# A change to a kernel

A Trainium2 kernel in Tile. Each change is traced through the code before it is run; then its result is given, and at the end why.

## The inputs

From the reference program:

~~~python
D_MODEL = 1024
BATCH = 1
SEQ = 1024
DEPTH = 2
GRID_W = 64
CTX_LEN = 256
EPS = 1e-6
F_GROUPS = 4
F_GROUP_DIM = D_MODEL // 16
F_WIDTH = F_GROUPS * F_GROUP_DIM
M_HEADS = 4
M_HEAD_DIM = 3 * D_MODEL // 32
M_WIDTH = M_HEADS * M_HEAD_DIM
M_CHUNK = 64
K_CONV = 5
A_HEADS = 4
A_NOPE = 64
A_ROPE = 32
A_V = 3 * D_MODEL // 32
A_WIDTH = A_HEADS * A_V
Q_LORA = D_MODEL // 4
KV_LORA = D_MODEL // 8
Q_BLOCK = 128
ROPE_THETA = 10000.0
MLP_HIDDEN = 4 * D_MODEL
IN_WIDTHS = (F_WIDTH, M_WIDTH, M_WIDTH, M_WIDTH, M_WIDTH, 4 * M_HEADS, Q_LORA, KV_LORA, A_ROPE)
IN_WIDTH = F_WIDTH + 4 * M_WIDTH + 4 * M_HEADS + Q_LORA + KV_LORA + A_ROPE
MIX_WIDTH = F_WIDTH + M_WIDTH + A_WIDTH
kernel_name = "hybrid_fourier_mlstm_mla_dit_block"
_drawn_inputs = setup_inputs
def setup_inputs(seed: int = 0) -> dict:
    key = jax.random.key(seed)
    ks = jax.random.split(key, 24)
    nrm = lambda k, shape, s: jax.random.normal(k, shape, jnp.float32) * s
    gain = lambda k, shape: 1.0 + 0.02 * jax.random.normal(k, shape, jnp.float32)
    f_bias = jnp.linspace(3.0, 6.0, M_HEADS, dtype=jnp.float32)
    z = jnp.zeros((M_HEADS,), jnp.float32)
    gate_base = jnp.concatenate([z, f_bias, z, f_bias])
    return {
        "x": nrm(ks[0], (BATCH, SEQ, D_MODEL), 1.0),
        "c": nrm(ks[1], (BATCH, D_MODEL), 1.0),
        "ctx": nrm(ks[2], (BATCH, CTX_LEN, D_MODEL), 1.0),
        "c_ctx": nrm(ks[3], (D_MODEL,), 1.0),
        "w_mod": nrm(ks[4], (DEPTH, D_MODEL, 6 * D_MODEL), 0.5 * D_MODEL ** -0.5),
        "b_mod": nrm(ks[5], (DEPTH, 6 * D_MODEL), 0.01),
        "g_norm1": gain(ks[6], (DEPTH, D_MODEL)),
        "g_norm2": gain(ks[7], (DEPTH, D_MODEL)),
        "w_in": nrm(ks[8], (DEPTH, D_MODEL, IN_WIDTH), D_MODEL ** -0.5),
        "b_gates": gate_base[None, :] + nrm(ks[9], (DEPTH, 4 * M_HEADS), 0.1),
        "conv_qk": nrm(ks[10], (DEPTH, K_CONV, 2 * M_WIDTH), K_CONV ** -0.5),
        "g_mlstm": gain(ks[11], (DEPTH, M_WIDTH)),
        "g_q_norm": gain(ks[12], (DEPTH, Q_LORA)),
        "g_kv_norm": gain(ks[13], (DEPTH, KV_LORA)),
        "w_uq": nrm(ks[14], (DEPTH, Q_LORA, A_HEADS * (A_NOPE + A_ROPE)), Q_LORA ** -0.5),
        "w_ukv": nrm(ks[15], (DEPTH, KV_LORA, A_HEADS * (A_NOPE + A_V)), KV_LORA ** -0.5),
        "w_out": nrm(ks[16], (DEPTH, MIX_WIDTH, D_MODEL), MIX_WIDTH ** -0.5),
        "w_up": nrm(ks[17], (DEPTH, D_MODEL, MLP_HIDDEN), D_MODEL ** -0.5),
        "w_down": nrm(ks[18], (DEPTH, MLP_HIDDEN, D_MODEL), MLP_HIDDEN ** -0.5),
        "g_final": gain(ks[19], (D_MODEL,)),
    }
def setup_inputs(seed=0):
    import zlib
    import numpy as np
    out = dict(_drawn_inputs(seed))
    spreads = {}
    factors = {'ctx': 3.681,
     'g_norm1': 8.0,
     'g_norm2': 4.488,
     'g_mlstm': 8.0,
     'g_q_norm': 8.0,
     'g_kv_norm': 8.0,
     'g_final': 2.858}
    for name, (base, spread) in spreads.items():
        noise = np.random.default_rng([zlib.crc32(name.encode()), seed]).standard_normal(out[name].shape)
        drawn = base * np.exp(spread * noise) if base else spread * noise
        out[name] = __import__('jax').numpy.asarray(drawn.astype(out[name].dtype))
    for name, factor in factors.items():
        out[name] = (out[name] * factor).astype(out[name].dtype)
    return out
~~~

## The kernel

This version passes the check below. Parts that the changes do not touch are left out, as marked.

~~~python
import concourse.bass as bass
import concourse.tile as tile
from concourse import mybir
F32 = mybir.dt.float32
F32R = mybir.dt.float32r
I32 = mybir.dt.int32
AF = mybir.ActivationFunctionType
ALU = mybir.AluOpType
AX = mybir.AxisListType
PSUM = bass.MemoryType.PSUM
D = 1024
NL = 1024
NCX = 256
NT = NL + NCX
EPS = 1e-6
HID = 4096
BLK = [(0, 512, 0), (512, 512, 0), (1024, 256, 1)]
V_C, V_BM, V_G1, V_G2, V_GF, V_CV, V_GM, V_GQ, V_GK, V_BG = 0, 16, 112, 128, 144, 152, 212, 218, 222, 224
NV = 226
C_ID, C_CC, C_SS, C_MK, C_AR, C_RP, C_AC = 0, 128, 256, 384, 640, 1152, 2176
# ... lines 21 to 26 stand in the diff
    def nm(s):
        uid[0] += 1
        return f"{s}_{uid[0]}"
    seen, alias = {}, {}
    def T(pool, shape, dt=F32, tag=None, **kw):
        if tag in alias:
            tag, kw = alias[tag], {}
            if isinstance(tag, tuple):
                pool, tag = tag
        assert kw == seen.setdefault((id(pool), tag), kw) or not kw, tag
        kw = seen[(id(pool), tag)]
        return pool.tile(list(shape), dt, tag=tag, name=nm(tag), **kw)
    keep = []
    class Pools:
        def __init__(self):
            self.l = []
        def __call__(self, name, bufs=1, side="left", space=None):
            kw = dict(name=nm(name), bufs=bufs, reuse_waits="tile")
            if space is not None:
                kw["space"] = space
            else:
                kw["side"] = side
            cm = tc.tile_pool(**kw)
            p = cm.__enter__()
            keep.append(p)
            self.l.append(cm)
            return p
        def close(self):
            for cm in reversed(self.l):
                cm.__exit__(None, None, None)
            self.l = []
    V, S, G, PE = nc.vector, nc.scalar, nc.gpsimd, nc.tensor
    def f32(ap):
        return ap.bitcast(F32)
    dram = Pools()
    dp = dram("dram", space=bass.MemoryType.DRAM)
    def DT(name, shape):
        return T(dp, shape, F32, tag=name)
    cpool = Pools()
    cst = cpool("const")
    ident = T(cst, [128, 128], tag="cst")
    nc.sync.dma_start(ident, A["cst"][:, :128])
    vec = T(cst, [128, NV], tag="vec")
    nc.sync.dma_start(vec, A["vec"])
    ones = T(cst, [128, 128], tag="ones")
    V.memset(ones, 1.0)
    modT = [T(cst, [128, 2, 48], tag=f"mod{l}") for l in range(2)]
# ... lines 74 to 80 stand in the diff
    V.memset(kcol[:, 1:2], 2.282174203884313)
    def mm3(ps, lh, ll, rh, rl, first, last):
        PE.matmul(ps, lh, rh, start=first, stop=False)
        PE.matmul(ps, lh, rl, start=False, stop=False)
        PE.matmul(ps, ll, rh, start=False, stop=last)
    def split(dst, src, hi=None, lo=None):
        (hi or S).activation(dst[0], src, AF.Copy) if (hi is None or hi is S) else hi.tensor_copy(dst[0], src)
        (lo or G).tensor_tensor(dst[1], src, f32(dst[0]), ALU.subtract)
    ring = None
    NRING = 10
    wcnt = [0, 9]
    def wunit(src):
        f = T(ring, [128, 512], tag="wf", bufs=3)
        nc.sync.dma_start(f, src)
        r = T(ring, [128, 2, 512], F32R, tag="wr", bufs=NRING)
        wcnt[0] += 1
        split((r[:, 0], r[:, 1]), f, lo=V if wcnt[0] < wcnt[1] and wcnt[0] % 2 else G)
        return r
    def rstd_small(y, v, n, pool, rows=128):
        hv = T(pool, [128, 16], tag="rs_h")[:rows, :n]
        V.tensor_scalar(hv, v, -0.5, None, ALU.mult)
        V.tensor_scalar(y.bitcast(I32), v.bitcast(I32), -0.5, 1597463007.0, ALU.mult, ALU.add)
        t = T(pool, [128, 16], tag="rs_t")[:rows, :n]
        for _ in range(3):
# ... lines 105 to 116 stand in the diff
        rstd_small(y[:, :nt], v[:, :nt], nt, pool)
        dg = T(pool, [128, 512], tag="rb_d")
        pb = T(psp, [128, 512], tag=tag)
        for t in range(nt):
            sl = slice(t * 128, (t + 1) * 128)
            V.tensor_scalar(dg[:, sl], ident, y[:, t:t + 1], None, ALU.mult)
            PE.matmul(pb[:, sl], ones, dg[:, sl], start=True, stop=True)
        return pb
    xs = [DT(f"xs{b}", [128, 8, BLK[b][1]]) for b in range(3)]
    dq = DT("dq", [384, NT])
    dk = DT("dk", [384, NT])
    dv = DT("dv", [NT, 768])
    du = DT("du", [256, NT])
    dg_ = DT("dgt", [16, NT])
# ... lines 131 to 136 left out
    dW = DT("dW", [104, 128])
    dy = DT("dy", [1024, NT])
    dC = DT("dC", [2, 10, 96, 388])
    dsm = DT("dsm", [4, 3, 512])
    drc = DT("drc", [4, 3, 512])
# ... lines 142 to 148 stand in the diff
                yield
        sb = T(pool, [4, 512], tag="gvs")
        V.tensor_copy(sb, ps[:4, :])
        p2 = T(psp[1], [128, 512], tag=tags[1])
        for i in range(4):
            PE.matmul(p2[:, 2 * i:2 * i + 2], sb[:, i * 128:(i + 1) * 128], sel, start=True, stop=True)
        V.tensor_tensor(
            modT[l][:, :, c * 4:(c + 1) * 4],
            p2[:, 0:8].rearrange("p (j w) -> p w j", w=2),
            vec[:, V_BM + 48 * l + 4 * c:V_BM + 48 * l + 4 * c + 4].unsqueeze(1).to_broadcast([128, 2, 4]),
            ALU.add)
        if c == 3:
            make_G(l, 0)
# ... lines 162 to 167 stand in the diff
    def pull(g, n):
        for _ in range(n):
            try:
                next(g)
            except StopIteration:
                return False
        return True
    def make_G(l, i):
        for w in range(2):
# ... lines 177 to 189 stand in the diff
        for k in range(8):
            t = T(pool, [128, 512], tag="md_t")[:, :n]
            V.scalar_tensor_tensor(t, xt[:, k, :], Gm[l][i][:, w, k:k + 1], R[:, :n], ALU.mult, ALU.mult)
            sh = modT[l][:, w, 24 * i + k:24 * i + k + 1]
            if k % 2 == 0:
                S.activation(h[:, 0, k, :], t, AF.Identity, bias=sh)
                V.scalar_tensor_tensor(h[:, 1, k, :], t, sh, f32(h[:, 0, k, :]), ALU.add, ALU.subtract)
            else:
                S.activation(t, t, AF.Identity, bias=sh)
                split((h[:, 0, k, :], h[:, 1, k, :]), t)
    big = {}
    def open_ring(sd):
        nonlocal ring
        ring = Pools()
        rp = ring("ring", side=sd)
        closer, ring = ring, rp
        return closer
    def open_big(sd, b):
        p = Pools()
        big[b] = p("big", side=sd)
        return p
    def h_tile(b):
        return T(big[b], [128, 2, 8, BLK[b][1]], F32R, tag=f"A{b}")
    side = "right"
    other = "left"
    rings = [open_big(side, 0), open_big(side, 2), open_ring(side), open_big(side, 1)]
    hT = [h_tile(b) for b in range(3)]
    def open_ip(sd):
        p = Pools()
# ... lines 219 to 226 stand in the diff
    xp = st("xp", side=other)
    xT = [T(xp, [128, 8, BLK[b][1]], tag=f"x{b}") for b in range(3)]
    ss = [T(xp, [128, BLK[b][1]], tag=f"ss{b}") for b in range(3)]
    wk = st("startup", side=other)
    seen[(id(wk), "sm")] = dict(bufs=3)
    seen[(id(wk), "gw")] = dict(bufs=6)
    alias["md_t"] = alias["rb_d"] = "sm"
    alias["sq"] = "gw"
    def in_psum():
        p = Pools()
        return p, p("psm", bufs=4, space=PSUM), p("pst", bufs=2, space=PSUM), p("psg", bufs=2, space=PSUM)
    ipp, psm, pst, psg = in_psum()
    gt = T(wk, [128, 16], tag="sm")
# ... lines 240 to 247 stand in the diff
        if b:
            S.copy(xT[b][:, :, 0:1], modT[0][:, 0, 0:8].unsqueeze(2))
        for q in range(4):
            nc.sync.dma_start(xT[b][:, 2 * q:2 * q + 2], A["x"][:, 2 * q:2 * q + 2, t0:t0 + n])
        for k in range(8):
            if k:
                sq = T(wk, [128, 512], tag="sq")
            dst = sq if k else ss[b]
            S.activation(dst[:, :n], xT[b][:, k], AF.Square)
            if k:
                V.tensor_tensor(ss[b][:, :n], ss[b][:, :n], sq[:, :n], ALU.add)
        if b == 0:
            R = rstd_bcast(ss[b], n, D, wk, pst, "t")
# ... lines 261 to 278 left out
    gv = gemv([(0, c) for c in range(4)], ipwk, (psg, pst), ("gv", "t"), load=wunit0)
# ... lines 280 to 292 left out
    for l in range(2):
        last = l == 1
        ctx_all = not last
        ap_ = Pools()
        if l:
            side, other = other, side
            ip, ipwk = open_ip(side)
        wk = ipwk
        prep = ap_("prep", side=other)
        krw = T(prep, [128, NT], tag="krw")
        ckn = T(prep, [128, 2, NT], F32R, tag="ckn")
        cqn = T(prep, [128, 2, 2, NT], F32R, tag="cqn")
        aT = T(prep, [128, 104], tag="aT")
        wkT = T(prep, [128, 104], tag="wkT")
        flT = T(prep, [128, 104], tag="flT")
        decb = T(prep, [96, 80], tag="decb")
        wq = T(prep, [128, 2, 1024], F32R, tag="wq")
# ... lines 310 to 319 stand in the diff
            for k in range(8):
                w_ = r[k // 2]
                mm3(ps[:, :n], w_[:, 0, k % 2, sl], w_[:, 1, k % 2, sl], hT[b][:, 0, k, :], hT[b][:, 1, k, :], k == 0, k == 7)
            return ps
        todo = [6, 0, 1, 5, 4, 3, 7, 8]
        ahead = [unit(l, 2) if l else unit0]
        def fetch():
# ... lines 327 to 334 stand in the diff
        cv = Pools()
        cvp = cv("cv", side=other)
# ... lines 337 to 343 stand in the diff
            if len(tiles) > 1:
                pair = T(cvp, [128, 1286], tag=("rb", "ac")[nlow // 2 % 2])
            for j in range(len(tiles)):
                ps = fm(r, tiles[j], b)
                o = pair[:, 512 * j:512 * j + 512] if len(tiles) > 1 else T(wk, [128, 512], tag="ev")
                S.copy(o[:, :n], ps[:, :n])
                raw.append(o)
                accum_ss(s2, o[:, :n], j, wk, n)
            R = rstd_bcast(s2, n, 128 * len(tiles), wk, pst, "t")
            for j, o in enumerate(raw):
                V.scalar_tensor_tensor(o[:, :n], o[:, :n], g[:, j:j + 1], R[:, :n], ALU.mult, ALU.mult)
                split((dst[:, 0, j, t0:t0 + n], dst[:, 1, j, t0:t0 + n]), o[:, :n], lo=V)
# ... lines 356 to 362 stand in the diff
                    mm3(ps[:, :256], hT[b][:, 0, k, sl], hT[b][:, 1, k, sl], r[k // 2][:, 0, k % 2, :], r[k // 2][:, 1, k % 2, :], k == 0, k == 7)
                rows = slice(t0 + t * 128, t0 + (t + 1) * 128)
                nv = (256, 128, 0)[u]
                o = T(wk, [128, 256], tag="vo")
                if nv:
                    S.copy(o[:, :nv], ps[:, :nv])
                if nv < 256:
                    S.activation(o[:, nv:], ps[:, nv:256], AF.Tanh, scale=0.5)
                nc.sync.dma_start(dv[rows, u * 256:(u + 1) * 256], o)
        r = unit_()
        r1 = unit_(False)
        for b in range(3):
            t0, n, w = BLK[b]
            if b < 2 or ctx_all:
                for i in range(2):
                    ps = fm(r, i, b)
                    o = T(wk, [128, 512], tag="ev")
                    S.copy(o[:, :n], ps[:, :n])
# ... lines 381 to 386 stand in the diff
            t0, n, w = BLK[b]
            ps = fm(r, 0, b)
            gst = T(wk, [16, 512], tag="gst")
            S.activation(gst[:, :n], ps[:16, :n], AF.Identity, bias=vec[:16, V_BG + l:V_BG + l + 1])
            nc.sync.dma_start(dg_[:, t0:t0 + n], gst[:, :n])
            S.copy(krw[64:128, t0:t0 + n], ps[64:128, :n])
            lownorm(r, (1,), b, vec[:, V_GK + l:V_GK + l + 1], ckn.unsqueeze(2))
            if b < 2 or ctx_all:
                lownorm(r1, (0, 1), b, vec[:, V_GQ + 2 * l:V_GQ + 2 * l + 2], cqn)
        fetch()
        gpp = Pools()
        gp = gpp("gp", side=other)
# ... lines 399 to 407 left out
        S.activation(ab, ab, AF.Exp, scale=-1.0)
# ... lines 409 to 465 left out
        nc.sync.dma_start(decb, ddc.partition_broadcast(96) if False else ddc.to_broadcast([96, 80]))
# ... lines 467 to 469 left out
        S.activation(wi, cm, AF.Exp, bias=mc[:, 0:1], scale=-1.0)
        nc.sync.dma_start(dW, wi)
        wkr = T(gp, [104, 128], tag="lf")
        S.activation(wkr, a_, AF.Exp, bias=mc[:, 1:2])
        V.tensor_tensor(cm, cm, bt, ALU.add)
        S.activation(cm, cm, AF.Exp, bias=kcol[:104, 1:2], scale=-1.0)
        for w_, src, n0 in ((wq, A["w_uq"][l], 1024), (wkv, A["w_ukv"][l], 640)):
            for c0 in range(0, n0, 512):
                c1 = min(n0, c0 + 512)
# ... lines 479 to 484 stand in the diff
                r = unit_()
                if ti == 0:
                    for src, dst in ((a_, aT), (wkr, wkT), (cm, flT)):
                        ps = T(pst, [128, 512], tag="t")
                        PE.transpose(ps[:, :104], src, ident[:104, :104])
                        V.tensor_copy(dst, ps[:, :104])
            dst = (dq, dk)[ti // 3]
            cx = ctx_all or ti >= 3
            W = 1286 if cx else 1028
            i = ti % 3
            if True:
                rb = T(cvp, [128, 1286], tag="rb")
                G.memset(rb[:, 0:2], 0.0)
                G.memset(rb[:, 1026:1028], 0.0)
                if cx:
                    G.memset(rb[:, 1284:1286], 0.0)
                for b in range(3 if cx else 2):
                    t0, n, w = BLK[b]
                    ps = fm(r, ti % 2, b)
                    o0 = 2 + t0 + 2 * w
                    S.activation(rb[:, o0:o0 + n], ps[:, :n], AF.Copy, scale=0.5)
                ac = T(cvp, [128, 1286], tag="ac")
                W4 = W - 4
                wv = cvh[:, ti * 5:ti * 5 + 5]
                V.tensor_scalar(ac[:, :W4], rb[:, :W4], wv[:, 0:1], None, ALU.mult)
                for k in range(1, 5):
                    V.scalar_tensor_tensor(ac[:, :W4], rb[:, k:k + W4], wv[:, k:k + 1], ac[:, :W4], ALU.mult, ALU.add)
                S.activation(rb[:, :W4], ac[:, :W4], AF.Tanh)
                V.scalar_tensor_tensor(ac[:, :W4], rb[:, :W4], 1.0, ac[:, :W4], ALU.add, ALU.mult)
                rows = slice(i * 128, (i + 1) * 128)
# ... lines 515 to 521 stand in the diff
            v_tiles(r, 1, b)
# ... lines 523 to 528 stand in the diff
        ipp.close()
        alias.clear()
        for p_ in reversed(rings):
            p_.close()
        border = (0, 2, 1) if ctx_all else (0, 1)
        blocks = [(h, qb) for h in range(4) for qb in border]
        nb = len(border)
        xpp0 = Pools()
        xp0 = xpp0("x0", side=side)
        mx = Pools()
# ... lines 539 to 547 stand in the diff
            return slice(ci * 128, (ci + 1) * 128)
        def fourier(fo):
            tb = T(fo, [128, 4, 2, 2, 256], F32R, tag="tb")
            for i in range(4):
                nc.gpsimd.dma_start(tb[:, i], A["dft"][:, i])
            cc = T(fo, [128, 2, 128], tag="cc")
            nc.sync.dma_start(cc, A["cst"][:, C_CC:C_CC + 256].rearrange("p (d t) -> p d t", d=2))
            acol = T(fo, [128, 2], F32R, tag="acol")
            nc.gpsimd.dma_start(acol, A["cst"][:, C_AC:C_AC + 2])
            ar = tb[0:1, 3, 0, 0, :]
            nn = NT if ctx_all else NL
            CC, SS = cc[:, 0], cc[:, 1]
            for i in range(2):
                sl = slice(i * 128, (i + 1) * 128)
# ... lines 562 to 565 left out
                for (o, N, scl) in ((0, NL, 1.0), (NL, NCX, 2.0))[:2 if ctx_all else 1]:
# ... lines 567 to 604 left out
                    for q in range(2):
                        pa = T(psL, [128, 512], tag="l")
                        for e in ((1, 0) if lat else (0,)):
                            nt = 2 if lat else 1
# ... lines 609 to 620 left out
                    pa, pb = pp
# ... lines 622 to 633 left out
                    pc = T(psL, [128, 512], tag="l")
                    nt = 2 if lat else 1
# ... lines 636 to 643 left out
        def mlstm(mlp_):
# ... lines 645 to 654 left out
            for p in range(9):
                for d in range(2):
# ... lines 657 to 666 left out
                    wv = T(mlp_, [128, 4, 128], tag="Mb", bufs=2)
                    G.tensor_tensor(wv[:, :, :97], vc, wcol.unsqueeze(2).to_broadcast([128, 4, 97]), ALU.mult)
                    pc = T(psL, [128, 512], tag="l")
# ... lines 670 to 758 left out
        scale = 96.0 ** -0.5
        rope = T(kp, [128, NL], tag="rope")
        nc.sync.dma_start(rope[64:128], A["cst"][64:128, C_RP:C_RP + NL])
        KT = [T(xp0, [128, 4096], F32R, tag="x0")[:97, :2 * NT].rearrange("p (l t) -> p l t", l=2), T(kp, [97, 2, NT], F32R, tag="KT")]
        Vt = [T(atp, [128, 2, 2, 2, 97], F32R, tag=f"Vt{i}") for i in range(5)]
        Qs, Pr = {}, {}
        def k_rope():
# ... lines 766 to 771 left out
            for b in range(3):
                t0, n, w = BLK[b]
# ... lines 774 to 791 left out
        def k_piece(h, b):
            t0, n, w = BLK[b]
# ... lines 794 to 797 left out
            K = KT[h % 2]
            split((K[0:64, 0, tt], K[0:64, 1, tt]), ps[:64, :n], lo=V)
        def q_piece(h, b):
            t0, n, w = BLK[b]
            tt = slice(t0, t0 + n)
            Q = T(kp, [97, 2, 512], F32R, tag="Q", bufs=3)
            ps = T(psM, [128, 512], tag="m")
            for k in range(2):
                cols = slice(512 * k + 128 * h, 512 * k + 128 * h + 128)
                mm3(ps[:, :n], wq[:, 0, cols], wq[:, 1, cols], cqn[:, 0, k, tt], cqn[:, 1, k, tt], k == 0, k == 1)
            qf = T(kp, [96, 512], tag="qf")
            if w == 0:
                S.copy(qf[:64, :n], ps[:64, :n])
                q1 = T(kp, [96, 512], tag="q1")
                V.tensor_tensor(qf[64:96, :n], ps[64:96, :n], rope[64:96, tt], ALU.mult)
                V.tensor_tensor(q1[64:96, :n], ps[96:128, :n], rope[96:128, tt], ALU.mult)
                V.tensor_tensor(qf[64:96, :n], qf[64:96, :n], q1[64:96, :n], ALU.add)
            else:
# ... lines 816 to 844 stand in the diff
            nqt = nq // 128
            ya = T(atp, [97, 512], tag="ya", bufs=2)
            S.copy(ya[:, :nq], po[:97, :nq])
            nc.sync.dma_start(dsm[h, qb:qb + 1, :nq], ya[96:97, :nq])
            rc = T(atp, [128, 4], tag="rc", bufs=2)
            nc.sync.dma_start(rc[:, :nqt], dsm[h, qb, :nq].rearrange("(c p) -> p c", p=128))
            V.reciprocal(rc[:, :nqt], rc[:, :nqt])
            nc.sync.dma_start(drc[h, qb, :nq].rearrange("(c p) -> p c", p=128), rc[:, :nqt])
            Rb = T(atp, [96, 512], tag="Rb", bufs=2)
            nc.sync.dma_start(Rb[:, :nq], drc[h, qb:qb + 1, :nq].to_broadcast([96, nq]))
            G.tensor_tensor(ya[:96, :nq], ya[:96, :nq], Rb[:, :nq], ALU.mult)
            nc.sync.dma_start(dy[640 + 96 * h:736 + 96 * h, tt], ya[:96, :nq])
        xT, ss, yT, wo = [None] * 3, [None] * 3, [None] * 3, []
# ... lines 858 to 863 left out
        def load_y(b):
            t0, n, w = BLK[b]
            yT[b] = h_tile(b)
            for k in range(8):
                yf = T(wk, [128, 512], tag=("yf", "yf2")[k % 2])
                nc.sync.dma_start(yf[:, :n], dy[k * 128:(k + 1) * 128, t0:t0 + n])
                split((yT[b][:, 0, k], yT[b][:, 1, k]), yf[:, :n], lo=V)
        def out_tile(j, b):
            t0, n, w = BLK[b]
            r = wo[j]
            xo = T(wk, [128, 512], tag="xo", bufs=2)
            nc.sync.dma_start(xo[:, :n], xs[b][:, j] if l else A["x"][:, j, t0:t0 + n])
            ps = T(psm, [128, 512], tag="mm")
            for k in range(8):
                mm3(ps[:, :n], r[k // 4][:, 0, k % 4], r[k // 4][:, 1, k % 4], yT[b][:, 0, k], yT[b][:, 1, k], k == 0, k == 7)
            V.scalar_tensor_tensor(xT[b][:, j], ps[:, :n], modT[l][:, w, 16 + j:17 + j], xo[:, :n], ALU.mult, ALU.add)
            accum_ss(ss[b], xT[b][:, j], j, wk, n)
# ... lines 881 to 890 left out
        tot = sum(steps[:-1])
        def side_work():
            nonlocal fq, mlq
            if mlq is not None:
                quota["m"] += quota["rm"]
                while quota["m"] >= 1:
                    quota["m"] -= 1
                    if not pull(gm_, 1):
                        mlq.close()
                        mlq = None
                        fq = Pools()
                        quota["g"] = fourier(fq("fo", side=other))
                        break
            elif quota["g"] is not None:
                quota["f"] += quota["rf"]
                while quota["f"] >= 1:
                    quota["f"] -= 1
                    if not pull(quota["g"], 1):
                        quota["g"] = None
# ... lines 910 to 916 stand in the diff
            bg = []
            if qb == 0:
                for b in border[1:]:
                    bg += prepare(h, b)
            elif qb == 1 and h < 3:
                bg = [lambda b=b: k_piece(h + 1, b) for b in range(3)] + prepare(h + 1, 0)
            lastb = bi == len(blocks) - 1
            if lastb:
                while mlq is not None or quota["g"] is not None:
# ... lines 926 to 931 left out
                wk = atp
                pm0 = Pools()
                psm = pm0("psm0", bufs=2, space=PSUM)
                x_tiles(xp0, (0,))
            Q, K = Qs[h, qb], KT[h % 2]
            po = T(psV, [128, 512], tag="v")
            nbg = len(bg)
            for i, kt in enumerate(kts):
# ... lines 940 to 942 left out
                S.activation(pf[:, :nq], ps[:, :nq], AF.Exp, scale=scale)
                PT = T(atp, [128, 2, 512], F32R, tag="PT", bufs=5)
                split((PT[:, 0, :nq], PT[:, 1, :nq]), pf[:, :nq], lo=(V, G, G)[kt % 3])
                v = Vt[kt // 2]
                mm3(po[:97, :nq], v[:, 0, kt % 2, h % 2], v[:, 1, kt % 2, h % 2], PT[:, 0, :nq], PT[:, 1, :nq], i == 0, i == len(kts) - 1)
                if h == 1 and qb == 1 and kt % 2:
# ... lines 949 to 952 left out
                    side_work()
                elif i == 0:
                    wo.append(wtile(A["w_out"][l, 0]))
                    for b in border[:-1]:
# ... lines 957 to 965 stand in the diff
        rings.append(open_big(other, 1))
# ... lines 967 to 975 stand in the diff
            if b == 1:
                load_y(b)
            for j in range(5):
                out_tile(j, b)
        for j in range(5, 8):
            wo.append(wtile(A["w_out"][l, j]))
        h2 = []
        for b in range(nb):
            for j in range(5, 8):
                out_tile(j, b)
# ... lines 986 to 996 stand in the diff
        NG = HID // 256
        ss = [T(xp if b else xp0, [128, BLK[b][1]], tag=f"ss{b}") for b in range(nb)]
        def up_block(wu, b):
            n = BLK[b][1]
            res = []
            for g in range(2):
                ps = T(psu, [128, 512], tag="u")
                for k in range(8):
                    mm3(ps[:, :n], wu[g][k // 4][:, 0, k % 4], wu[g][k // 4][:, 1, k % 4], h2[b][:, 0, k], h2[b][:, 1, k], k == 0, k == 7)
                rr = T(wk, [128, 512], tag="rr", bufs=2)
                S.activation(rr[:, :n], ps[:, :n], AF.Relu)
                V.scalar_tensor_tensor(rr[:, :n], ps[:, :n], 0.0, rr[:, :n], ALU.max, ALU.mult)
                a = T(wk, [128, 2, 512], F32R, tag="a", bufs=6)
# ... lines 1010 to 1016 stand in the diff
            for j in range(8):
                ps = T(psd, [128, 512], tag="d")
                sl = slice(j % 4 * 128, (j % 4 + 1) * 128)
                for i in range(2):
                    wd_ = wd[i][j // 4]
                    mm3(ps[:, :n], wd_[:, 0, sl], wd_[:, 1, sl], a[i][:, 0, cs_], a[i][:, 1, cs_], i == 0, i == 1)
# ... lines 1023 to 1041 stand in the diff
                    late.pop()()
                late.append(lambda: mod_next(b))
        late = []
        def mod_next(b):
# ... lines 1046 to 1059 stand in the diff
                    (down_block if pend[3] < NG - 1 else last_down)(*pend)
                pend = (wd, b, a, g)
        pull(gv, 1000)
        last_down(*pend)
        if late:
            late.pop()()
        mp.close()
        alias.clear()
        xpp.close()
        xpp0.close()
    for p_ in reversed(rings):
        p_.close()
    cpool.close()
    dram.close()
def host_arrays(inputs):
# ... lines 1075 to 1081 stand in the diff
    cols = [np.concatenate([R(1792, 1808), np.resize(R(1792, 1808), 48), kr, partner(kr), R(2064, 2192)]), R(1808, 2064)]
    cols += [R(a, a + 256) for a in (0, 256, 512, 768, 1024, 1280, 1536)]
    w = g["w_in"].reshape(2, 8, 128, -1).transpose(0, 2, 1, 3)
    A["w_in"] = np.ascontiguousarray(np.stack([w[..., i] for i in cols], axis=1))
    qi = []
    for h in range(4):
        b = np.arange(96 * h, 96 * h + 96)
        qi += [b, partner(b[64:])]
    w = g["w_uq"].reshape(2, 2, 128, 384).transpose(0, 2, 1, 3)[..., np.concatenate(qi)]
    A["w_uq"] = np.ascontiguousarray(w.reshape(2, 128, 1024))
    ki = [R(160 * h, 160 * h + 64) for h in range(4)] + [R(160 * h + 64, 160 * h + 160) for h in range(4)]
    A["w_ukv"] = np.ascontiguousarray(g["w_ukv"][..., np.concatenate(ki)])
    A["w_out"] = np.ascontiguousarray(g["w_out"].reshape(2, 8, 128, 8, 128).transpose(0, 3, 2, 1, 4).reshape(2, 8, 128, 1024))
    A["w_up"] = np.ascontiguousarray(g["w_up"].reshape(2, 8, 128, 32, 128).transpose(0, 3, 2, 1, 4).reshape(2, 32, 128, 1024))
# ... lines 1096 to 1137 left out
def make(A, dbg=None):
# ... lines 1139 to 1147 left out
def kernel(**inputs):
    from concourse.bass_utils import run_bass_kernel_spmd
    A = host_arrays(inputs)
# ... lines 1151 to 1154 left out
~~~

## The check

Each version is built for the chip and then run in the instruction-level simulator with its race detector on. The run must end, and the outputs must be finite and agree with the reference within bounds. A version can fail by a data race, a semaphore race, a deadlock, NaN or inf, wrong values, a read of memory that it has not written, or a refusal by the build. The simulator fills memory that was never written with NaN and refuses most reads of bytes that still belong to an earlier tile. Tile gives a tile its slot at its first write; tiles of one tag take their slots in the order in which the code first writes them, while other ready work may be reordered; a deadlock over slots is found when the kernel is built.

## Change 1, to the kernel above

~~~diff
--- before.py
+++ after.py
@@ -21,6 +21,14 @@
 NCST = 2178
 BIG = 1e30
 RM = 0.7
+GR = (2, 0, 1, 1)
+RF = 0.18
+LT = (3,)
+PK0 = (1, 2, 4, 5, 7)
+PK1 = (1, 3, 5, 7)
+PK2 = ()
+SE0, SE1 = 0, 1
+ORD = (-2, -1, 0, 1, 0, 2, 1, 2)
 def build(tc, A, out, dbg=None):
     nc = tc.nc
     uid = [0]
@@ -74,7 +82,6 @@
     Gm = [[T(cst, [128, 2, 8], tag=f"G{l}{i}") for i in range(2)] for l in range(2)]
     gmh = T(cst, [128, 6], tag="gmh")
     V.tensor_scalar(gmh, vec[:, V_GM:V_GM + 6], 0.5, None, ALU.mult)
-    cs = T(cst, [128, 8, 4], F32R, tag="cs")
     sel = T(cst, [4, 2], tag="sel")
     V.tensor_tensor(sel, ident[:4, 0:2], ident[:4, 2:4], ALU.add)
     kcol = T(cst, [128, 4], tag="kcol")
@@ -105,12 +112,11 @@
             V.tensor_tensor(t, y, y, ALU.mult)
             V.tensor_tensor(t, t, hv, ALU.mult)
             V.scalar_tensor_tensor(y, t, 1.5, y, ALU.add, ALU.mult)
-    def rstd_bcast(ss, n, width, pool, psp, tag, pa=None):
+    def rstd_bcast(ss, n, width, pool, psp, tag):
         nt = n // 128
-        if pa is None:
-            pa = T(psp, [128, 512], tag=tag)
-            for t in range(nt):
-                PE.matmul(pa[:, t:t + 1], ss[:, t * 128:(t + 1) * 128], ones[:, 0:1], start=True, stop=True)
+        pa = T(psp, [128, 512], tag=tag)
+        for t in range(nt):
+            PE.matmul(pa[:, t:t + 1], ss[:, t * 128:(t + 1) * 128], ones[:, 0:1], start=True, stop=True)
         v = T(pool, [128, 4], tag="rb_v")
         V.tensor_scalar(v[:, :nt], pa[:, :nt], 1.0 / width, EPS, ALU.mult, ALU.add)
         y = T(pool, [128, 4], tag="rb_y")
@@ -142,7 +148,7 @@
     def gemv_round(l, c, pool, psp, tags, load=wunit):
         ps = T(psp[0], [128, 512], tag=tags[0])
         for k in range(8):
-            r = load(A["w_mod"][l, k * 128:(k + 1) * 128, c * 512:(c + 1) * 512])
+            r = load(A["w_md"][k * 128:(k + 1) * 128, c * 512:(c + 1) * 512])
             for hl in range(2):
                 PE.matmul(ps[:4, :], cs[:, k, :], r[:, hl, :], start=k + hl == 0, stop=k + hl == 8)
             if k < 7:
@@ -162,6 +168,34 @@
         if c == 9:
             make_G(l, 1)
         yield
+    def gemv_v(l, tiles, psp, tag, pool, wt):
+        ga = T(cst, [128, 2, 48], tag="ga")
+        for kh in range(2):
+            cb = []
+            for w in range(2):
+                pc = T(psp, [128, 512], tag=tag)
+                for t in range(4):
+                    dg = T(pool, [128, 128], tag="dg")
+                    V.tensor_scalar(dg, ident, cf[:, 4 * kh + t, w:w + 1], None, ALU.mult)
+                    PE.matmul(pc[:, t * 128:(t + 1) * 128], ones, dg, start=True, stop=True)
+                cb.append(pc)
+                yield
+            for j in tiles:
+                f = T(wt[0], [128, 512], tag=wt[1])
+                nc.sync.dma_start(f, A["w_mt"][l, j, :, 512 * kh:512 * kh + 512])
+                for w in range(2):
+                    junk = T(cst, [128, 512], mybir.dt.bfloat16, tag="junk")
+                    V.scalar_tensor_tensor(junk, f, 1.0, cb[w], ALU.mult, ALU.mult, accum_out=(ga, modT[l])[kh][:, w, j:j + 1])
+                yield
+        a, n = tiles[0], len(tiles)
+        r = slice(a, a + n)
+        m = modT[l][:, :, r]
+        V.tensor_tensor(m, m, ga[:, :, r], ALU.add)
+        V.tensor_tensor(m, m, vec[:, V_BM + 48 * l + a:V_BM + 48 * l + a + n].unsqueeze(1).to_broadcast([128, 2, n]), ALU.add)
+        for i in range(2):
+            if 8 + 24 * i in tiles:
+                make_G(l, i)
+        yield
     def gemv(todo, *a, **kw):
         for l, c in todo:
             yield from gemv_round(l, c, *a, **kw)
@@ -177,13 +211,13 @@
             sc = modT[l][:, w, 8 + 24 * i:16 + 24 * i]
             V.scalar_tensor_tensor(Gm[l][i][:, w], sc, 1.0, vec[:, (V_G1, V_G2)[i] + 8 * l:(V_G1, V_G2)[i] + 8 * l + 8],
                                    ALU.add, ALU.mult)
-    def accum_ss(ss, x, j, pool, n):
+    def accum_ss(ss, x, j, pool, n, eng=None):
         if j == 0:
             S.activation(ss[:, :n], x, AF.Square)
         else:
             sq = T(pool, [128, 512], tag="sq")
             S.activation(sq[:, :n], x, AF.Square)
-            G.tensor_tensor(ss[:, :n], ss[:, :n], sq[:, :n], ALU.add)
+            (eng or G).tensor_tensor(ss[:, :n], ss[:, :n], sq[:, :n], ALU.add)
     def modulate(l, i, b, xt, ss, h, pool, psp, tag):
         n, w = BLK[b][1], BLK[b][2]
         R = rstd_bcast(ss, n, D, pool, psp, tag)
@@ -219,8 +253,9 @@
         e = p("ev", side=sd)
         w = p("wk", side=sd)
         seen[(id(e), "ev")] = dict(bufs=2)
+        seen[(id(w), "gt")] = dict(bufs=2)
         alias["rb_d"] = "sq"
-        alias["gvs"] = alias["vo"] = alias["ev"] = (e, "ev")
+        alias["gst"] = alias["gvs"] = alias["vo"] = alias["ev"] = (e, "ev")
         return p, w
     ip, ipwk = open_ip(side)
     st = Pools()
@@ -240,8 +275,9 @@
     V.tensor_scalar(gt, vec[:, V_C:V_C + 16], 0.5, None, ALU.mult)
     th = T(wk, [128, 16], tag="gth")
     S.activation(th, gt, AF.Tanh)
-    cf = T(wk, [128, 8, 2], tag="gcf")
+    cf = T(cst, [128, 8, 2], tag="cf")
     V.scalar_tensor_tensor(cf.rearrange("p k w -> p w k"), th.rearrange("p (w k) -> p w k", w=2), 1.0, gt.rearrange("p (w k) -> p w k", w=2), ALU.add, ALU.mult)
+    cs = T(wk, [128, 8, 4], F32R, tag="cs")
     split((cs[:, :, 0:2], cs[:, :, 2:4]), cf, lo=V)
     def load_x(b):
         t0, n, _ = BLK[b]
@@ -310,10 +346,10 @@
         wkv = T(prep, [128, 2, 640], F32R, tag="wkv")
         if l:
             ipp, psm, pst, psg = in_psum()
-        gv = gemv([(0, c) for c in range(4, 12)] if l == 0 else [], wk, (psg, pst), ("gv", "t"))
-        u_ = 0
+        gv = gemv_v(0, range(16, 48), psg, "gv", wk, (wk, "gt")) if l == 0 else iter(())
+        rate = GR[0]
         def fm(r, i, b):
-            pull(gv, 2 if u_ > 2 else 1)
+            pull(gv, rate)
             n = BLK[b][1]
             ps = T(psm, [128, 512], tag="mm")
             sl = slice(i * 128, (i + 1) * 128)
@@ -327,8 +363,6 @@
             if todo:
                 ahead.append(unit(l, todo.pop(0)))
         def unit_(pre=True):
-            nonlocal u_
-            u_ += 1
             if pre:
                 fetch()
             return ahead.pop(0)
@@ -337,7 +371,7 @@
         nlow = 0
         def lownorm(r, tiles, b, g, dst):
             t0, n, w = BLK[b]
-            s2 = T(wk, [128, 512], tag="s2", bufs=2)
+            s2 = T(wk, [128, 512], tag="s2")
             raw = []
             nonlocal nlow
             nlow += 1
@@ -356,7 +390,7 @@
         def v_tiles(r, u, b):
             t0, n, w = BLK[b]
             for t in range(n // 128):
-                pull(gv, 1)
+                pull(gv, rate)
                 ps = T(psm, [128, 512], tag="mm")
                 for k in range(8):
                     sl = slice(t * 128, (t + 1) * 128)
@@ -381,6 +415,7 @@
                     nc.sync.dma_start(du[i * 128:(i + 1) * 128, t0:t0 + n], o[:, :n])
             v_tiles(r1, 0, b)
         fetch()
+        rate = GR[1]
         r = unit_()
         r1 = unit_(False)
         for b in range(3):
@@ -479,6 +514,7 @@
                 f = T(ring, [128, 512], tag="wf", bufs=3)
                 nc.sync.dma_start(f[:, :c1 - c0], src[:, c0:c1])
                 split((w_[:, 0, c0:c1], w_[:, 1, c0:c1]), f[:, :c1 - c0])
+        rate = GR[2]
         cvh = vec[:, V_CV + 30 * l:V_CV + 30 * l + 30]
         for ti in (4, 5, 2, 3, 0, 1):
             if ti % 2 == 0:
@@ -515,7 +551,7 @@
                 nc.sync.dma_start(dst[rows, :NL], ac[:, :NL])
                 if cx:
                     nc.sync.dma_start(dst[rows, NL:], ac[:, NL + 2:NL + 2 + NCX])
-        pull(gv, 1000)
+        rate = GR[3]
         r = unit_()
         r1 = unit_(False)
         for b in ((0, 2, 1) if ctx_all else (2, 0, 1)):
@@ -523,6 +559,7 @@
             p0 = tc.cur_priority
             if b < 2 or ctx_all:
                 v_tiles(r1, 2, b)
+        pull(gv, 1000)
         gpp.close()
         cv.close()
         ip.close()
@@ -539,9 +576,8 @@
         kp = mx("kp", side=side)
         atp = mx("at", side=side)
         psS = mx("psS", bufs=2, space=PSUM)
-        psT = mx("psT", bufs=1, space=PSUM)
         psV = mx("psV", bufs=1, space=PSUM)
-        psM = mx("psM", bufs=2, space=PSUM)
+        psM = mx("psM", bufs=3, space=PSUM)
         lq = Pools()
         psL = lq("psL", bufs=2, space=PSUM)
         def tok(ci):
@@ -816,29 +852,28 @@
                 S.copy(qf[:, :n], ps[:96, :n])
             split((Q[:96, 0, :n], Q[:96, 1, :n]), qf[:, :n], lo=G)
             Qs[h, b] = Q
-        def max_piece(h, qb, qs):
-            q0, nq, w = BLK[qb]
+        def max_piece(h, qb, qs, i):
             Q, K = Qs[h, qb], KT[h % 2]
-            if qs == 0:
-                Pr[h, qb] = T(psT, [128, 512], tag="t")
-            pr = Pr[h, qb]
-            kbs = [0, 1, 2] if w == 0 else [2]
-            mx4 = T(atp, [128, 4], tag="mx4", bufs=2)
-            for i, b in enumerate(kbs):
-                t0, n, _ = BLK[b]
-                ps = T(psM, [128, 512], tag="m")
-                PE.matmul(ps[:, :n], Q[:96, 0, qs * 128:qs * 128 + 128], K[:96, 0, t0:t0 + n], start=True, stop=True)
-                V.tensor_reduce(mx4[:, i:i + 1], ps[:, :n], AX.X, ALU.max)
-            m1 = mx4
-            if len(kbs) > 1:
-                m1 = T(atp, [128, 1], tag="m1", bufs=2)
-                V.tensor_reduce(m1, mx4[:, :len(kbs)], AX.X, ALU.max)
-            PE.transpose(pr[0:1, qs * 128:(qs + 1) * 128], m1[:, 0:1], ident)
-            if qs == nq // 128 - 1:
-                split((Q[96:97, 0, :nq], Q[96:97, 1, :nq]), pr[0:1, :nq], lo=V)
+            if (h, qb) not in Pr:
+                Pr[h, qb] = T(atp, [128, 4, 4], tag="mx", bufs=2)
+            t0, n, _ = BLK[i]
+            ps = T(psM, [128, 512], tag="m")
+            PE.matmul(ps[:, :n], Q[:96, 0, qs * 128:qs * 128 + 128], K[:96, 0, t0:t0 + n], start=True, stop=True)
+            V.tensor_reduce(Pr[h, qb][:, qs, i:i + 1], ps[:, :n], AX.X, ALU.max)
+        def max_row(h, qb, kbs):
+            Q, nq = Qs[h, qb], BLK[qb][1]
+            nt = nq // 128
+            m1 = T(atp, [128, 4], tag="m1", bufs=2)
+            V.tensor_reduce(m1[:, :nt], Pr[h, qb][:, :nt, kbs[0]:kbs[-1] + 1], AX.X, ALU.max)
+            pr = T(psM, [128, 512], tag="m")
+            for t in range(nt):
+                PE.transpose(pr[0:1, t * 128:(t + 1) * 128], m1[:, t:t + 1], ident)
+            split((Q[96:97, 0, :nq], Q[96:97, 1, :nq]), pr[0:1, :nq], lo=V)
         def prepare(h, qb):
+            kbs = [0, 1, 2] if qb < 2 else [2]
             r = [lambda: q_piece(h, qb)]
-            return r + [lambda qs=qs: max_piece(h, qb, qs) for qs in range(BLK[qb][1] // 128)]
+            r += [lambda qs=qs, i=i: max_piece(h, qb, qs, i) for qs in range(BLK[qb][1] // 128) for i in kbs]
+            return r + [lambda: max_row(h, qb, kbs)]
         def finish(h, qb, po):
             q0, nq, w = BLK[qb]
             tt = slice(q0, q0 + nq)
@@ -910,7 +945,7 @@
                         break
         nm_ = 18 + 4 * (10 if ctx_all else 8) - len(bg) + 1
         nf_ = (7 if ctx_all else 4) * 2 + 1
-        quota = dict(m=0.0, f=0.0, g=None, rm=nm_ / (tot * RM), rf=nf_ / (tot * 0.18))
+        quota = dict(m=0.0, f=0.0, g=None, rm=nm_ / (tot * RM), rf=nf_ / (tot * RF))
         for bi, (h, qb) in enumerate(blocks):
             q0, nq, w = BLK[qb]
             kts = list(range(10)) if w == 0 else [8, 9]
@@ -957,9 +992,11 @@
                         load_y(b)
                 elif i in (1, 3, 5, 7):
                     wo.append(wtile(A["w_out"][l, len(wo)]))
-                    out_tile(len(wo) - 2, 0)
+                    if i in LT:
+                        out_tile(LT.index(i), 0)
             finish(h, qb, po)
-        out_tile(4, 0)
+        for j in range(len(LT), 5):
+            out_tile(j, 0)
         pm0.close()
         alias.clear()
         mx.close()
@@ -967,9 +1004,14 @@
         xpp = Pools()
         xp = xpp("x12", side=side)
         x_tiles(xp, (1, 2)[:nb - 1])
+        mp = Pools()
+        wk = mp("wk", side=side)
+        seen[(id(wk), "rr")] = dict(bufs=2)
+        seen[(id(wk), "a")] = dict(bufs=6)
         op = Pools()
-        wk = op("wk", side=side, bufs=2)
-        seen[(id(wk), "md_t")] = dict(bufs=4)
+        mdp = op("md", side=side)
+        seen[(id(mdp), "md")] = dict(bufs=2 if ctx_all else 4)
+        alias.update(xo="a", yf="a", yf2="a", sq="rr", md_t=(mdp, "md"), rb_d=(mdp, "md"))
         psm = op("psm", bufs=6, space=PSUM)
         pst = op("pst", bufs=2, space=PSUM)
         for b in border[1:]:
@@ -986,11 +1028,10 @@
             h2.append(h_tile(b))
             modulate(l, 1, b, xT[b], ss[b], h2[b], wk, pst, "t")
         op.close()
-        mp = Pools()
-        wk = mp("wk", side=side)
+        alias.clear()
         alias["sq"] = alias["rb_d"] = "rr"
         alias["md_t"] = "a"
-        alias["gvs"] = "rr"
+        alias["dg"] = "rr"
         psu = mp("psu", bufs=3, space=PSUM)
         psd = mp("psd", bufs=3, space=PSUM)
         pst = mp("pst", bufs=2, space=PSUM)
@@ -1010,7 +1051,7 @@
                 split((a[:, 0, :n], a[:, 1, :n]), rr[:, :n], lo=V)
                 res.append(a)
             return res
-        def down_block(wd, b, a, g, c0=0, n=None):
+        def down_block(wd, b, a, g, c0=0, n=None, eng=None):
             w = BLK[b][2]
             n = n or BLK[b][1]
             cs_ = slice(c0, c0 + n)
@@ -1023,19 +1064,36 @@
                 xj = xT[b][:, j, cs_]
                 V.scalar_tensor_tensor(xj, ps[:, :n], modT[l][:, w, 40 + j:41 + j], xj, ALU.mult, ALU.add)
                 if g == NG - 1:
-                    accum_ss(ss[b][:, cs_], xj, j, wk, n)
-        def final(b, c0, n):
+                    accum_ss(ss[b][:, cs_], xj, j, wk, n, (None, V)[eng or 0])
+        def final(b, c0, n, psp, tag, pk):
             cs_ = slice(c0, c0 + n)
-            R = rstd_bcast(ss[b][:, cs_], n, D, wk, pst, "t")
+            R = rstd_bcast(ss[b][:, cs_], n, D, wk, psp, tag)
+            Rs = T(wk, [128, 512], tag="Rs", bufs=2)
+            S.copy(Rs[:, :n], R[:, :n])
+            yield
             for k in range(8):
-                o = T(wk, [128, 512], tag="a")
-                V.scalar_tensor_tensor(o[:, :n], xT[b][:, k, cs_], vec[:, V_GF + k:V_GF + k + 1], R[:, :n], ALU.mult, ALU.mult)
+                o = T(wk, [128, 512], tag="o", bufs=6)
+                g_ = vec[:, V_GF + k:V_GF + k + 1]
+                if k in pk:
+                    S.activation(xT[b][:, k, cs_], xT[b][:, k, cs_], AF.Copy, scale=g_)
+                    G.tensor_tensor(o[:, :n], xT[b][:, k, cs_], Rs[:, :n], ALU.mult)
+                else:
+                    V.scalar_tensor_tensor(o[:, :n], xT[b][:, k, cs_], g_, R[:, :n], ALU.mult, ALU.mult)
                 nc.sync.dma_start(out[:, k, BLK[b][0] + c0:BLK[b][0] + c0 + n], o[:, :n])
+            yield
         def last_down(wd, b, a, g):
             if last:
-                for c0, n in (((0, 512),) if b == 0 else ((0, 256), (256, 256))):
-                    down_block(wd, b, a, g, c0, n)
-                    final(b, c0, n)
+                if b == 0:
+                    down_block(wd, b, a, g)
+                    return
+                alias["sq"] = "sq"
+                seen[(id(wk), "sq")] = dict(bufs=2)
+                f = [final(0, 0, 512, pst, "t", PK0), final(1, 0, 256, pst, "t", PK1), final(1, 256, 256, psu, "u", PK2)]
+                for o_ in ORD:
+                    if o_ < 0:
+                        down_block(wd, b, a, g, 256 * (o_ + 2), 256, (SE0, SE1)[o_ + 2])
+                    else:
+                        pull(f[o_], 1)
             else:
                 down_block(wd, b, a, g)
                 if late:
@@ -1046,14 +1104,14 @@
             nc.sync.dma_start(xs[b], xT[b])
             hT[b] = h_tile(b)
             modulate(l + 1, 0, b, xT[b], ss[b], hT[b], wk, pst, "t")
-        gv = gemv([(1, c) for c in range(12)] if l == 0 else [], wk, (pst, pst), ("t", "t"))
+        gv = gemv_v(1, range(48), pst, "t", wk, (ring, "wf")) if l == 0 else iter(())
         pend = None
         for g in range(NG):
             wu = [wtile(A["w_up"][l, 2 * g + i]) for i in range(2)]
             wd = [[wunit(A["w_dn"][l, 2 * g + i][:, 512 * q:512 * q + 512]) for q in range(2)] for i in range(2)]
             for b in range(nb):
                 a = up_block(wu, b)
-                if late:
+                if late and not last:
                     late.pop()()
                 pull(gv, 2)
                 if pend is not None:
@@ -1075,7 +1133,9 @@
     import numpy as np
     g = {k: np.asarray(v) for k, v in inputs.items()}
     f = np.float32
-    A = {"x": np.ascontiguousarray(np.concatenate([g["x"][0], g["ctx"][0]]).reshape(NT, 8, 128).transpose(2, 1, 0)), "w_mod": np.ascontiguousarray(g["w_mod"])}
+    A = {"x": np.ascontiguousarray(np.concatenate([g["x"][0], g["ctx"][0]]).reshape(NT, 8, 128).transpose(2, 1, 0))}
+    A["w_md"] = np.ascontiguousarray(g["w_mod"][0, :, :2048])
+    A["w_mt"] = np.ascontiguousarray(g["w_mod"].transpose(0, 2, 1)).reshape(2, 48, 128, 1024)
     kr = np.arange(2192, 2224)
     partner = lambda i: i.reshape(2, 2, 8)[:, ::-1].reshape(-1)
     R = lambda a, b: np.arange(a, b)
~~~

### Trace

1. The hunks, in order.
 - Tuning constants `GR`, `RF`, `LT`, `PK*`, `ORD` are added.
 - `cs` leaves `cst`; `rstd_bcast` loses its `pa` argument.
 - `gemv_round` reads `A["w_md"]`, the first 2048 columns of layer 0.
 - New generator `gemv_v`: PSUM pair `cb`, tiles `dg`, `f`, `junk`, `ga`, accumulators in `modT[l]`.
 - `accum_ss` gains `eng`; `open_ip` gains tag `gt` with 2 slots and the alias of `gst`.
 - `cf` moves to `cst`, `cs` to the startup pool.
 - Layer 0 uses `gemv_v(0, range(16, 48), psg, "gv", ...)` with `rate`; the drain moves after the v tiles.
 - `psT` goes and `psM` grows to 3; `max_piece` is split and `max_row` added.
 - `out_tile` placement follows `LT`.
 - `mp`/`wk` open before `op`, with tags `rr`, `a`; `op` opens `mdp` with tag `md`.
 - `down_block`, `final` and `last_down` are reordered for the last layer.
 - The MLP generator becomes `gemv_v(1, range(48), pst, "t", wk, (ring, "wf"))`; `late` is gated by `not last`.
 - `host_arrays` builds `w_md` and `w_mt`.

2. `gemv_v` operands. Is `V.scalar_tensor_tensor(junk, f, 1.0, cb[w], ...)` legal? `f` is in SBUF and `cb[w]` in PSUM, so there is one PSUM tensor input, which the Trainium skill's PSUM page allows for VectorE. `junk` is bf16 in SBUF. The diagonal matmuls have `start=True, stop=True` on disjoint 128-column slices; no later matmul accumulates onto them, so cleared bits lose nothing.

3. Algebra of `gemv_v`. With kh=0, columns 0:512 of `w_mt` meet `cf[:, 0..3]` and land in `ga`; with kh=1, columns 512:1024 meet `cf[:, 4..7]` and land in `modT[l]`. `m = m + ga + bias` joins the halves. `w_mt` is `[2, 48, 128, 1024]`, row j*128+p, which matches. `make_G(l, i)` fires when 8 or 32 is in `tiles`: for range(16,48) only i=1; for range(48) both.

4. Layer 0, first half. Tiles 0..15 come from `gemv([(0, c) for c in range(4)], ...)`, whose c==3 calls `make_G(l, 0)`; columns 16..47 come from `gemv_v`. `pull(gv, 1000)` precedes `ipp.close()`, and columns 16 and above are first read in `out_tile`. This part is in order. The drain of the startup generator is in left-out lines.

5. Attention PSUM. psS 2, psV 1, psM 3 and psL 2 make 8 banks, as 2+1+1+2+2 did. `max_row` reads `Pr[..., kbs[0]:kbs[-1]+1]`: columns 0..2 for qb 0 and 1, column 2 for qb 2, exactly those `max_piece` wrote. No unwritten column is read.

6. `out_tile` with `LT = (3,)`: `wo` has one entry at i=0, two at i=1 and three at i=3, where `out_tile(0, 0)` uses `wo[0]`. By i=7 there are five, so `range(1, 5)` uses `wo[1..4]`. All indices exist.

7. Tag checks in `T`: `rr` and `a` are preset to `dict(bufs=2)` and `dict(bufs=6)`; `up_block` passes the same, so the assertion holds. `md_t` maps to `(mdp, "md")`, a tuple, which `T` unpacks. `alias.clear()` follows `op.close()`.

8. Last-layer `ORD`: f0 is pulled at positions 2 and 4, f1 at 3 and 6, f2 at 5 and 7. Could f1's `pa`, `pb` starve with two "t" slots? f0's `pa` is free after `v`; f1 takes that slot, frees its own `pa`, and its `pb` reuses it while f0's `pb` stays held. f2 uses `psu`. No cycle appears here.

9. MLP generator: how many pulls does it need? For kh=0, `cb.append(pc); yield` gives 2 yields and the tile loop 48, so 50. For kh=1 another 50. The joining adds and both `make_G` calls sit after yield 100; they are traced only by pull 101.

10. How many pulls does the loop give? `pull(gv, 2)` runs once per (g, b): 16 * 3 = 48 iterations, 96 pulls. The removed generator needed 12 rounds of 8 = 96, with `make_G(l, 0)` at c==3, about pull 32. The new one cannot finish inside the loop; is it needed there?

11. Run the end of layer 0 (`last` False, nb=3).
 - (15,0): `pend` is (14,2), so `down_block`. Pulls so far 92.
 - (15,1): `pull(gv, 2)` makes 94; `pend[3]` is 15, so `last_down` for b=0 runs the else branch, `down_block`, then `late.append(lambda: mod_next(b))`.
 - (15,2): after `up_block`, `if late and not last: late.pop()()` runs `mod_next(0)`, before this iteration's pull.

12. State then: 94 pulls, that is 50 + 2 + 42, so kh=1 has covered j=0..41. The add of `ga`, the bias add and `make_G(1, 0)` are not yet traced. `pull(gv, 1000)` comes after the loop.

13. `mod_next(0)` calls `modulate(l + 1, 0, 0, ...)`, which issues `V.scalar_tensor_tensor(t, xt[:, k, :], Gm[l][i][:, w, k:k + 1], ...)` with `Gm[1][0]`. Who wrote it? The only writer is `make_G(1, 0)`; the printed constants block allocates `Gm` with no memset. The read is traced ahead of the write, so the dependency tracker would order the later `make_G` after the read, not before. Its eight scalars are never-written bytes. `sh = modT[1][:, 0, k]` in the same call holds only the kh=1 half without bias, so it would be wrong too.

14. Could it be a slot deadlock first? At pull 94 `cb` holds both slots of `pst` "t", and `rstd_bcast` wants a "t" tile. The remaining readers of `cb` (j=42..47) need only `wf`, `junk` and VectorE, none of which depends on `pa`, so they can run ahead and release the slots. No cycle is shown. A tile read with no slot could also be caught in the build, but the defect is the same unwritten read.

15. Blocks 1 and 2: `mod_next(1)` is appended in (15,2) and popped in the `last_down` after `pull(gv, 1000)`; `mod_next(2)` follows. Both see the finished tables. Only block 0 is early.

16. Weighing: the missing `Gm[1][0]` is certain on every schedule, since it is fixed by trace order (94 pulls against 101). Wrong `modT[1]` shifts come behind it, and NaN in the outputs would only be its consequence. The forecast is a failure by reading memory that was never written, with a deadlock over "t" slots as the lesser possibility.

Verdict before the run: it reads memory that it has not written, or goes out of bounds (chance of passing: 4 in 100).

### Result

The version read memory that it had not written, or went out of bounds.

~~~text
RuntimeError: Attempt to read data for sbuf tensor G10_10_70 (id: 13) accessed memory that's uninitialized
~~~

## Trying a fix

Steps 9 to 13 found this fault. `G10_10_70` begins with tag `G10`, which is `Gm[1][0]`; its writer `make_G(1, 0)` needs pull 101, but `mod_next(0)` reads it after 94. The loop's pull count must reach 101 sooner, which also completes `modT[1]`.

~~~diff
--- before.py
+++ after.py
@@ -1114,5 +1114,5 @@
                 if late and not last:
                     late.pop()()
-                pull(gv, 2)
+                pull(gv, 3)
                 if pend is not None:
                     (down_block if pend[3] < NG - 1 else last_down)(*pend)
~~~

Three pulls per iteration reach 101 in the thirty-fourth of 48, at (11, 1), long before `mod_next(0)`. Both halves, the bias and both `make_G` calls are then traced first, and the `cb` tiles no longer contend with `rstd_bcast` for the two "t" slots. Denser use of `wf`, `rr` and "t" changes the schedule but adds no tile or slot. The remaining risk is a fault in layer 1, such as in the reordered `final`, hidden until now. Chance of passing: 87 in 100.

The patched version passed the check.

The run confirms that three pulls per iteration are enough, and that layer 1's new `final` order hid no further fault; the patched version was not run on a chip. The patch cures the fault. It gives up the generator's spread over the last 14 iterations. A drain of `gv` before `late.pop()()` would be another place. The forecast's "(11, 1)" is wrong: the thirty-fourth iteration is (11, 0).

## Why change 1 failed

The rule is Tile's: the order in which instructions are traced fixes the dependency, so in straight code a read traced ahead of its write is not made to wait for it unless the kernel adds a manual dependency. Before the change, `make_G(l, 0)` came at `c == 3`, at pull 32, which protected these lines. A chip would be harmed: block 0 of layer 1 would be scaled by whatever bytes the tile held (not run).

The trace in hindsight. Steps 9 to 13 decided it, and they hold. Step 13's second fault, the incomplete shifts in `modT[1]`, is real in the failing version and absent from the patched version, which joins the halves at the same pull. Step 14's doubt about the "t" slots is settled: a deadlock over slots is found when the kernel is built, and the failing version got as far as reading data. Its remark that a build might catch the read was a guess. Step 4 left the drain of the startup generator to left-out lines.

To carry over. When a generator pulled a fixed number of times per loop trip is rewritten, recount its yields up to the statement that writes each result, and compare that with the pulls made before the first reader is traced, not with the drain after the loop.
